# A change to a kernel

A Trainium2 kernel in Tile. Each change is traced through the code before it is run; then its result is given, and at the end why.

## The inputs

From the reference program:

~~~python
D_MODEL = 1024
BATCH = 1
SEQ = 512
DEPTH = 2
MEM_LEN = 256
BRANCH_WIDTH = D_MODEL // 2
N_BRANCH = 4
RWKV_HEAD_DIM = 64
RWKV_HEADS = BRANCH_WIDTH // RWKV_HEAD_DIM
RWKV_LORA = 64
RWKV_GN_EPS = 64e-5
MLA_NOPE = 64
MLA_ROPE = 32
MLA_V = 64
MLA_HEADS = BRANCH_WIDTH // MLA_V
MLA_Q_LORA = 3 * D_MODEL // 8
MLA_KV_LORA = D_MODEL // 4
ROPE_THETA = 10000.0
Q_BLOCK = 128
CONV_KERNEL = 31
XATTN_HEADS = 4
XATTN_HEAD_DIM = BRANCH_WIDTH // XATTN_HEADS
DEEPNORM_ALPHA = (2.0 * DEPTH) ** 0.25
DEEPNORM_BETA = (8.0 * DEPTH) ** -0.25
LN_EPS = 1e-5
RMS_EPS = 1e-6
MASK_VALUE = -1e30
RWKV_SHIFT_COLS = 3 * BRANCH_WIDTH + 2 * RWKV_LORA
SPLIT_SIZES = (
    RWKV_SHIFT_COLS, BRANCH_WIDTH,
    MLA_Q_LORA, MLA_KV_LORA, MLA_ROPE, BRANCH_WIDTH,
    2 * BRANCH_WIDTH, BRANCH_WIDTH,
    BRANCH_WIDTH, BRANCH_WIDTH,
    N_BRANCH * D_MODEL,
)
SPLIT_POINTS = tuple(int(s) for s in np.cumsum(SPLIT_SIZES)[:-1])
IN_COLS = int(sum(SPLIT_SIZES))
~~~

The reference program's inputs, by name, type and shape:

~~~text
x: float32 [1, 512, 1024]
mem: float32 [1, 256, 1024]
positions: int32 [1, 512]
w_in: float32 [2, 1024, 10016]
b_gate: float32 [2, 4, 1024]
rwkv_mu: float32 [2, 1664]
rwkv_w0: float32 [2, 512]
rwkv_w2: float32 [2, 64, 512]
rwkv_a0: float32 [2, 512]
rwkv_a2: float32 [2, 64, 512]
rwkv_k_k: float32 [2, 512]
rwkv_k_a: float32 [2, 512]
rwkv_r_k: float32 [2, 8, 64]
rwkv_lnx_g: float32 [2, 512]
rwkv_lnx_b: float32 [2, 512]
mla_q_norm: float32 [2, 384]
mla_w_uq: float32 [2, 384, 768]
mla_kv_norm: float32 [2, 256]
mla_w_ukv: float32 [2, 256, 1024]
conv_w: float32 [2, 31, 512]
conv_b: float32 [2, 512]
conv_ln_g: float32 [2, 512]
conv_ln_b: float32 [2, 512]
xattn_w_mem_kv: float32 [2, 1024, 1024]
w_o_branch: float32 [2, 4, 512, 1024]
w_out: float32 [2, 1024, 1024]
ln_g: float32 [2, 1024]
ln_b: float32 [2, 1024]
~~~

## The kernel

This version passes the check below. Parts that the changes do not touch are left out, as marked.

~~~python
import math
from contextlib import ExitStack
import numpy as np
import concourse.bass as bass
import concourse.tile as tile
from concourse import mybir
from concourse._compat import with_exitstack
F32 = mybir.dt.float32
F32R = mybir.dt.float32r
BF16 = mybir.dt.bfloat16
I32 = mybir.dt.int32
U8 = mybir.dt.uint8
# ... lines 13 to 54 left out
class Plan:
# ... lines 56 to 69 left out
        self.slots = {}
# ... lines 71 to 98 left out
    def slot(self, key, bufs, name):
        q = self.slots.setdefault(key, [])
        q.append(name)
        if len(q) > bufs:
# ... lines 103 to 159 left out
class Engine:
    def __init__(self, plan, eng, key):
        self.plan, self.eng, self.key = plan, eng, key
    def __getattr__(self, name):
        f = getattr(self.eng, name)
        def call(*a, **k):
# ... lines 166 to 168 left out
            for d in (o if name in ("activation", "copy") or self.key == "POOL" else i).shape[1:]:
# ... lines 170 to 189 left out
class Space:
    def __init__(self, plan, pool, bufs):
        self.plan, self.pool, self.bufs, self.live = plan, pool, bufs, 0
    def take(self, shape, name, n=1, how="pe"):
        while self.live > self.bufs - n:
            yield lambda: self.live <= self.bufs - n
        self.live += n
        ts = [self.tile(shape, F32, "ps", name + "x" * i) for i in range(n)]
# ... lines 198 to 202 left out
    def tile(self, shape, dt, tag, name, bufs=None):
        t = self.pool.tile(shape, dt, tag=tag, name=name, **({} if bufs is None else {"bufs": bufs}))
        self.plan.slot((id(self.pool), tag), bufs or self.bufs, t.tensor.name)
        return t
@with_exitstack
def trunk_kernel(ctx: ExitStack, tc: tile.TileContext, A, out, dbg=None):
    nc = tc.nc
    plan = Plan(tc.keep_in_program_order)
    V, S, G = Engine(plan, nc.vector, "DVE"), Engine(plan, nc.scalar, "ACT"), Engine(plan, nc.gpsimd, "POOL")
# ... lines 212 to 237 left out
    def pool(bufs, **k):
        return Space(plan, ctx.enter_context(tc.tile_pool(bufs=bufs, **k)), bufs)
    cp = pool(1, name="cp")
    xp = pool(8, name="xp")
    wp = pool(WH, name="wp")
    up = ctx.enter_context(tc.tile_pool(name="up", bufs=U_SLOTS))
    sp = pool(2, name="sp")
    dp = ctx.enter_context(tc.tile_pool(name="dp", bufs=1, space=DRAM))
    pp = pool(2, name="pp", space=PSUM)
    pa = pool(2, name="pa", space=PSUM)
    pg = Space(plan, None, 0)
    bank = [None, 0]
    def banks(bufs):
        if bank[0]:
            bank[0].close()
        bank[0] = ExitStack()
        bank[1] += 1
        pg.pool = bank[0].enter_context(tc.tile_pool(name=f"pg{bank[1]}", bufs=bufs, space=PSUM, reuse_waits="tile"))
        pg.bufs = bufs
    banks(4)
    def u(name, cols=512, dt=F32, p=128):
        return up.tile([p, cols], dt, tag="u", name=name)
    def st(name, cols, bufs=8, dt=F32):
        return sp.tile([128, cols], dt, tag=f"st{cols}", name=name, bufs=bufs)
    def dump(name, ap):
        if dbg and name in dbg:
            DMA(dbg[name], ap)
    cst = cp.tile([128, NCST], F32, tag="cst", name="cst")
    def cc(n):
        return cst[:, CCOL[n][0]:CCOL[n][1]]
    ident, bones2 = cc("ident"), cc("bones2")
    reset = cp.tile([128, 256], BF16, tag="reset", name="reset")
    G.memset(reset, 1.0)
    G.memset(reset[:, 0:256:64], 0.0)
    idb = cp.tile([128, 128], BF16, tag="idb", name="idb")
    bones = cp.tile([128, 128], F32R, tag="bones", name="bones")
    causal = cp.tile([128, 128], BF16, tag="causal", name="causal")
    scr = [[dp.tile([64 * (n + 1), 256], F32, tag=f"scr{n}{i}", name=f"scr{n}{i}").rearrange("a b -> (a b)") for n in range(2)] for i in range(2)]
    zero = cp.tile([128, 64], F32, tag="zero", name="zero")
    G.memset(zero, 0.0)
    mhalf = cp.tile([128, 8], F32, tag="mhalf", name="mhalf")
    G.memset(mhalf, -0.5)
    tsh = cp.tile([128, 512], F32, tag="tsh", name="tsh")
    G.memset(tsh[:, 0:1], 0.0)
# ... lines 282 to 290 stand in the diff
        DMA(once, A["once"])
        pi = cp.tile([128, 4], I32, tag="pos", name="pos")
        DMA(pi, A["pos"])
        def run():
            V.tensor_copy(idb, ident)
            V.tensor_copy(bones, once[:, 0:128])
            V.tensor_copy(causal, once[:, 128:256])
            yield
        plan.spawn(run(), plan.done[once.tensor.name][0])
        plan.spawn(rotary(pi, once[:, 256:272]), plan.done[pi.tensor.name][0])
    def params(l):
        prm = cp.tile([128, NP], F32, tag="prm", name=f"prm{l}", bufs=2)
        DMA(prm, A["prm"][l])
        plan.due(prm)
        yield
        h = prm[:, PCOL["w0"]:]
        V.tensor_scalar(out=h, in0=h, scalar1=0.5, scalar2=None, op0=ALU.mult)
        g = PCOL["cln_g"]
        hp = cp.tile([128, 8], F32, tag="hprm", name=f"hprm{l}", bufs=2)
        V.tensor_scalar(out=hp, in0=prm[:, g:g + 8], scalar1=0.5, scalar2=None, op0=ALU.mult)
        om = cp.tile([128, 17], F32, tag="om", name=f"om{l}", bufs=2)
        V.tensor_scalar(out=om[:, 0:13], in0=prm[:, 0:13], scalar1=-1.0, scalar2=1.0, op0=ALU.mult, op1=ALU.add)
        ka = PCOL["k_a"]
        V.tensor_scalar(out=om[:, 13:17], in0=prm[:, ka:ka + 4], scalar1=-1.0, scalar2=1.0, op0=ALU.mult, op1=ALU.add)
        PRM[l] = prm, hp, om
    cos = cp.tile([128, 4, 16], F32, tag="cos", name="cos")
    sin = cp.tile([128, 4, 16], F32, tag="sin", name="sin")
    angles = []
    def rotary(pi, invf):
        pf = cp.tile([128, 4], F32, tag="posf", name="posf")
        V.tensor_copy(pf, pi)
        ang, n = u("ang", 64), u("nrot", 64)
        V.tensor_tensor(
            out=ang.rearrange("p (a b) -> p a b", a=4),
            in0=pf.unsqueeze(2).to_broadcast([128, 4, 16]),
            in1=invf.unsqueeze(1).to_broadcast([128, 4, 16]), op=ALU.mult)
        magic = 1.5 * 2.0 ** 23
        V.tensor_scalar(out=n, in0=ang, scalar1=1.0 / (2.0 * math.pi), scalar2=magic, op0=ALU.mult, op1=ALU.add)
        V.tensor_scalar(out=n, in0=n, scalar1=magic, scalar2=None, op0=ALU.subtract)
        rest = 2.0 * math.pi
        for p in (6.0, 0.28125, 15.0 / 8192.0, 27.0 / 2 ** 18, None):
            piece = rest if p is None else p
            rest -= piece
            V.scalar_tensor_tensor(out=ang, in0=n, scalar=-piece, in1=ang, op0=ALU.mult, op1=ALU.add)
            yield
        V.tensor_scalar(out=ang, in0=ang, scalar1=3.1415925, scalar2=-3.1415925, op0=ALU.min, op1=ALU.max)
        S.activation(sin.rearrange("p a b -> p (a b)"), ang, AF.Sin)
        V.scalar_tensor_tensor(out=n, in0=ang, scalar=-1.0, in1=ang, op0=ALU.mult, op1=ALU.max)
        V.tensor_scalar(out=n, in0=n, scalar1=-1.0, scalar2=math.pi / 2, op0=ALU.mult, op1=ALU.add)
        S.activation(cos.rearrange("p a b -> p (a b)"), n, AF.Sin)
        angles.append(True)
    def split(dst_h, dst_l, src):
        S.copy(dst_h, src)
        yield
        V.tensor_tensor(out=dst_l, in0=src, in1=dst_h.bitcast(F32), op=ALU.subtract)
    wlive = {"raw": 0, "hl": 0}
    def weights(name, src, parts, last=False):
        wlive["raw"] += 1
        cols = sum(parts)
        raw = wp.tile([128, 1024], F32, tag="wr", name=name, bufs=WR)[:, 0:cols]
# ... lines 351 to 383 left out
        ps = pp.tile([128, cols], F32, tag="pp", name="ps_" + name)
# ... lines 385 to 395 left out
    def wide(get, ps, lhs, wait=None):
# ... lines 397 to 422 left out
    def rstd_of(dst, src, scale, eps):
        n = src.shape[-1]
        if isinstance(scale, float):
            G.tensor_scalar(out=dst, in0=src, scalar1=scale, scalar2=eps, op0=ALU.mult, op1=ALU.add)
        else:
            G.tensor_tensor(out=dst, in0=src, in1=scale, op=ALU.mult)
            G.tensor_scalar(out=dst, in0=dst, scalar1=1.0, scalar2=eps, op0=ALU.mult, op1=ALU.add)
        G.tensor_tensor(out=dst, in0=dst, in1=mhalf[:, 0:n], op=ALU.pow)
# ... lines 431 to 437 left out
    def open_phase(name):
        phase[0] = ExitStack()
        return Space(plan, phase[0].enter_context(tc.tile_pool(name=name, bufs=1, reuse_waits="tile")), 1)
# ... lines 441 to 481 left out
    def layer_items(l):
        items = []
        L = {}
# ... lines 485 to 494 left out
        def ch_item(i, name, after, ready=None, picked=None):
# ... lines 496 to 516 left out
                        plan.due(x0[k])
                        yield
                        h = xp.tile([128, 512], F32R, tag="xh", name=f"xh{k}_0")
                        lo = xp.tile([128, 512], F32R, tag="xl", name=f"xl{k}_0")
                        yield from split(h, lo, x0[k])
                        X[0].append((h, lo))
                plan.spawn(splits())
                def later():
                    yield from params(0)
                    constants()
                    plan.t = 24000.0
                    yield
                    yield from load(lambda n: u(n, 512, F32R))
                plan.spawn(later(), 10000.0)
            yield
        def begin_rwkv(get):
            yield lambda: "mla" in L
            banks(2)
            L["rp"] = open_phase(f"rp{l}")
            lh, ll, lx = ([L["rp"].tile([128, 512], F32R, tag=n + x, name=n + x + t_) for x in "wa"] for n in ("lh", "ll", "lx"))
            L["lora"] = list(zip(lh, ll, lx))
            L["blk"] = [L["rp"].tile([64] + n, F32, tag=x, name=x + t_) for x, n in (("W", [16, 16]), ("ZT", [2, 16, 16]), ("tmpW", [56]))]
            raws = [u(f"raw{x}" + t_) for x in "wa"]
            for h in range(2):
                for half in HALF:
                    DMA(raws[h][half], A["w2a2"][l, HALF[h]])
            def parts():
                for h in range(2):
                    plan.due(raws[h])
                    yield
                    yield from split(lh[h], ll[h], raws[h])
            plan.spawn(parts())
        def mix(i, ps, dst):
            S.activation(tsh[:, 1:512], ps[:, 0:511], AF.Copy, scale=pr("mu", i))
            V.scalar_tensor_tensor(out=dst, in0=ps, scalar=PRM[l][2][:, i:i + 1], in1=tsh, op0=ALU.mult, op1=ALU.add)
        def wlal(ps):
            x = u("lora" + t_)
            mix(12, ps, x)
            S.activation(x[0:64], x[0:64], AF.Tanh)
            for h in range(2):
                m = L["lora"][h][2]
                S.copy(m[HALF[h]], x[HALF[h]])
# ... lines 559 to 565 stand in the diff
            return ap.rearrange("p (a b) w -> p b a w", b=2)
        def by2(ap):
            return ap.rearrange("p (a b) w -> p a b w", a=2)
        def both(ap):
            return ap.rearrange("p s (c w) -> p (s c) w", w=64)
        def rwkv_unit(j0, hf, rkv):
            t = f"_{l}_{j0}_{hf}"
            un = j0 + hf
            cs = slice(256 * hf, 256 * hf + 256)
            rr, kr, vr = ([x[n][:, cs] for x in rkv] for n in "rkv")
            js = list(enumerate((j0, j0 + 1)))
            om = PRM[l][2]
            bm = cc("bm")
            def rk(tag, shape, name=None, dt=F32, bufs=1):
                return L["rp"].tile([128] + shape, dt, tag=tag, name=(name or tag) + t, bufs=bufs)
            yield lambda: L["mids"] == un
            th, ta = rk("s0", [2, 256], "th"), rk("s1", [2, 256], "ta")
            for s, j in js:
                z, = yield from pa.take([128, 2, 256], f"zw{s}" + t)
                for i, (h, lo, x) in enumerate(L["lora"]):
                    MM(z[:, i, :], h[:, 128 * j:128 * j + 128], x[:, cs], start=True, stop=False)
                    MM(z[:, i, :], lo[:, 128 * j:128 * j + 128], x[:, cs], start=False, stop=True)
                yield
                S.activation(th[:, s], z[:, 0, :], AF.Tanh, scale=0.5, bias=hp("w0", j))
                S.activation(ta[:, s], z[:, 1, :], AF.Tanh, scale=0.5, bias=hp("a0", j))
                pa.free()
            S.activation(th, th, AF.Copy, scale=KAPPA, bias=KAPPA)
            yield
            cum, kk, sq = rk("s2", [2, 256], "cum"), rk("s3", [2, 256], "kk"), rk("s5", [2, 256], "sq")
            for s, j in js:
                V.tensor_tensor_scan(out=cum[:, s], data0=reset, data1=th[:, s], initial=0.0, op0=ALU.mult, op1=ALU.add)
# ... lines 597 to 604 stand in the diff
            V.scalar_tensor_tensor(out=bt, in0=ta, scalar=1.0, in1=kk, op0=ALU.add, op1=ALU.mult)
            V.scalar_tensor_tensor(out=bt, in0=bt, scalar=0.5, in1=E, op0=ALU.mult, op1=ALU.mult)
            for s, j in js:
                S.activation(w[:, s], ta[:, s], AF.Identity, scale=hp("k_a", j), bias=om[:, 13 + j:14 + j])
            yield
            AR = rk("AR", [2, 4, 2, 64])
            V.scalar_tensor_tensor(out=AR.rearrange("p s c m w -> p (s c) m w")[:, :, 0, :], in0=both(kk), scalar=-1.0, in1=D[:, :, 0:64], op0=ALU.mult, op1=ALU.mult)
            for s in SUB:
                V.tensor_tensor(out=AR[:, s, :, 1, :], in0=rr[s].rearrange("p (c w) -> p c w", c=4), in1=D[:, 4 * s:4 * s + 4, 1:65], op=ALU.mult)
            yield
            for s in SUB:
                V.tensor_tensor(out=w[:, s], in0=w[:, s], in1=kr[s], op=ALU.mult)
            V.tensor_tensor(out=kt, in0=w, in1=E, op=ALU.mult)
            yield
            g0, g1 = yield from pg.take([128, 2, 512], "g" + t, 2, "small")
            for s in SUB:
                for cp, c2, h in quads:
                    c = 2 * cp + c2
                    MM(g0[HALF[c2], h, 128 * s + 64 * cp:128 * s + 64 * cp + 64], bt[HALF[h], s, 64 * c:64 * c + 64], AR[HALF[h], s, c, 0], start=True, stop=True, four=True)
            for s in SUB:
                for cp, c2, h in quads:
                    c = 2 * cp + c2
                    MM(g0[HALF[c2], h, 256 + 2 * s + cp:257 + 2 * s + cp], sq[HALF[h], s, 64 * c:64 * c + 64], bones2[HALF[h], h:h + 1], start=True, stop=True, four=True)
            gvs = [g1[:, :, 256 * s:256 * s + 256].rearrange("p h (a w) -> p h a w", a=2) for s in SUB]
            for s in SUB:
                for cp, c2, h in quads:
                    c = 2 * cp + c2
                    MM(gvs[s][HALF[c2], h, cp], kt[HALF[h], s, 64 * c:64 * c + 64], AR[HALF[h], s, c].rearrange("p m w -> p (m w)"), start=True, stop=True, four=True)
            yield
            s1, rn = st("s1" + t, 8), rk("rn", [2, 4], bufs=2)
            V.tensor_scalar(out=s1.rearrange("p (a b) -> p a b", a=2), in0=g0[:, :, 256:260], scalar1=1e-24, scalar2=None, op0=ALU.max)
# ... lines 636 to 649 stand in the diff
            V.tensor_tensor(out=Mc, in0=Mc, in1=cc("m16").unsqueeze(1).to_broadcast([128, 8, 16]), op=ALU.mult)
            d1, d2 = scr[un % 2]
            W, ZT, tmp = L["blk"]
            zt = []
            def substitution():
                plan.due(Mc)
                yield
                DMA(d1.rearrange("(c p t) -> p c t", c=8, t=16), Mc)
                plan.due(d1)
                yield
                DMA(W.rearrange("p a b -> p (a b)"), d1.rearrange("(q e) -> q e", q=64), "W" + t)
                plan.done[W.tensor.name] = plan.done["W" + t]
                plan.due(W)
                yield
                zz = ZT[:, 0]
                G.tensor_scalar(out=zz, in0=W, scalar1=1.0, scalar2=0.0, op0=ALU.mult, op1=ALU.add)
                G.memset(zz.rearrange("p a b -> p (a b)")[:, 0:256:17], 1.0)
                for q in range(1, 15):
                    n = 15 - q
                    o = tmp[:, 0:q * n].rearrange("p (a b) -> p a b", a=q)
                    G.tensor_tensor(out=o, in0=zz[:, 0:q, q:q + 1].to_broadcast([64, q, n]),
                                    in1=W[:, q:q + 1, q + 1:16].to_broadcast([64, q, n]), op=ALU.mult)
                    G.tensor_tensor(out=zz[:, 0:q, q + 1:16], in0=zz[:, 0:q, q + 1:16], in1=o, op=ALU.add)
                    if q % 2:
                        yield
                G.tensor_scalar(out=ZT[:, 1], in0=zz.rearrange("p a b -> p b a"), scalar1=1.0, scalar2=0.0, op0=ALU.mult, op1=ALU.add)
                plan.due(ZT)
                yield
                DMA(d2.rearrange("(z q e) -> q z e", z=2, q=64), ZT.rearrange("p z a b -> p z (a b)"))
                plan.due(d2)
                yield
                zc, tc_, zq = (L["rp"].tile([128, 8, 16], F32, tag=n, name=n + t) for n in ("zc", "tc", "zq"))
                dz, dt = (d2[8 * 128 * 16 * i:8 * 128 * 16 * (i + 1)] for i in range(2))
                DMA(tc_, dt.rearrange("(e p t) -> p e t", e=8, t=16))
                d4 = dz.rearrange("(s h c p t) -> s h p c t", s=2, h=2, c=4, t=16)
                for s in SUB:
                    for h in range(2):
                        DMA(zc[HALF[h], 4 * s:4 * s + 4], d4[s, h])
                DMA(zq, dz.rearrange("(e p t) -> p e t", e=8, t=16))
                zt.extend((zc, tc_, zq))
                L["subs"] += 1
            plan.spawn(substitution())
            NQ = [rk(f"s{2 + s}", [4, 2, 64], f"NQ{s}") for s in SUB]
            mask = cst[:, CCOL["mstr"][0]:CCOL["minc"][1]]
            for s in SUB:
                yield "slack"
                V.tensor_tensor(out=NQ[s].rearrange("p (h a) m w -> p h a (m w)", h=2), in0=gvs[s],
                                in1=mask.unsqueeze(1).unsqueeze(1).to_broadcast([128, 2, 2, 128]), op=ALU.mult)
            pg.free()
            rbh, rbl = rk("s0", [2, 256], "rbh", F32R), rk("s1", [2, 256], "rbl", F32R)
            for s, j in js:
                yield "slack"
                V.scalar_tensor_tensor(out=w[:, s], in0=rr[s], scalar=pr("r_k", j), in1=w[:, s], op0=ALU.mult, op1=ALU.mult)
            S.copy(rbh, w)
            yield "slack"
            V.tensor_tensor(out=M8, in0=M8, in1=cc("moff").unsqueeze(1).to_broadcast([128, 8, 64]), op=ALU.mult)
            yield "slack"
            V.tensor_tensor(out=rbl, in0=w, in1=rbh.bitcast(F32), op=ALU.subtract)
            yield
            bo, = yield from pa.take([128, 512], "bo" + t)
            MM(bo, bones, rbl.rearrange("p s w -> p (s w)"), start=True, stop=False)
            MM(bo, bones, rbh.rearrange("p s w -> p (s w)"), start=False, stop=True)
            yield
            for s, j in js:
                yield "slack"
                if hf == 0:
                    L["yr"][j] = rkv[s]["r"]
                V.tensor_tensor(out=rr[s], in0=bo[:, 256 * s:256 * s + 256], in1=vr[s], op=ALU.mult)
            pa.free()
            BP = [rk(f"s{s}", [4, 128], f"BP{s}") for s in SUB]
            def tokens(n, src, dst):
                ps, = yield from pa.take([128, 512], f"tk{n}" + t)
                for s in SUB:
                    for cp in range(2):
                        TR(ps[:, 256 * s + 128 * cp:256 * s + 128 * cp + 128], src[s][:, 128 * cp:128 * cp + 128])
                yield
                dst = dst()
                for s in SUB:
                    S.copy(by2(dst[s]), ps[:, 256 * s:256 * s + 256].rearrange("p (a h w) -> p h a w", a=2, h=2))
                pa.free()
                return dst
            def place(tag, name):
                x = rk(tag, [2, 4, 64], name)
# ... lines 733 to 739 stand in the diff
            T, Q, Zd = (rk(n, [2, 4, 64]) for n in "TQZ")
            V.tensor_tensor(out=T.rearrange("p s c (b t) -> p (s c) b t", b=4), in0=tc_.unsqueeze(2).to_broadcast([128, 8, 4, 16]),
                            in1=bm.unsqueeze(1).unsqueeze(3).to_broadcast([128, 8, 4, 16]), op=ALU.mult)
            for x, src in ((Zd, zc), (Q, zq)):
# ... lines 744 to 749 stand in the diff
                for s in SUB:
                    for cp, c2, h in quads:
                        MM(x0[HALF[h], q, s, c2, cp], a[HALF[c2], s, 2 * h + cp], b[HALF[c2], s, 2 * h + cp], start=True, stop=True, four=True)
            one = [ident[half, half] for half in HALF]
            for s in SUB:
                for cp, c2, h in quads:
                    c = 2 * cp + c2
                    MM(y0[HALF[c2], 0, s, h, cp], bt[HALF[h], s, 64 * c:64 * c + 64], AR[HALF[h], s, c, 1], start=True, stop=True, four=True)
                for cp, c2, h in quads:
                    MM(y0[HALF[h ^ cp], 1, s, h, c2], AR[HALF[h], s, 2 * cp + c2, 0], one[h], start=True, stop=True, four=True)
            yield
            P, PT = rk("T", [2, 4, 64], "P"), rk("PT", [2, 4, 64])
            for s in SUB:
                S.copy(chunks(P[:, s]), x0[:, 0, s])
                V.tensor_copy(chunks(PT[:, s]), x0[:, 1, s])
            pg.free()
            def others():
                yield
                for s in SUB:
                    S.copy(by2(RA[s])[:, :, :, 64:128], y0[:, 1, s].rearrange("p h c w -> p c h w"))
                    V.tensor_tensor(out=by2(BP[s])[:, :, :, 64:128], in0=y0[:, 0, s],
                                    in1=cc("minc").unsqueeze(1).unsqueeze(1).to_broadcast([128, 2, 2, 64]), op=ALU.mult)
                pg.free()
                vt.extend((yield from tokens(2, vr, lambda: place("bt", "vt"))))
            vt = []
            RA = [rk(f"s{4 + s}", [4, 128], f"RA{s}") for s in SUB]
            L["read"] += hf
            plan.spawn(others())
            yield
            x1, = yield from pg.take([128, 2, 512], "x1" + t, 1, "small")
            x1 = x1.rearrange("p h (q s w) -> p q s h w", q=2, s=2)
            for q, a, b in ((0, P, Zd), (1, PT, P)):
                for s in SUB:
                    for cp, c2, h in quads:
                        MM(x1[HALF[c2], q, s, h, 64 * cp:64 * cp + 64], a[HALF[h], s, 2 * cp + c2], b[HALF[h], s, 2 * cp + c2], start=True, stop=True, four=True)
            yield
            PP, QQ = rk("T", [2, 4, 64], "PP"), rk("PT", [2, 4, 64], "QQ")
            hw = "p s (h a) w -> p s h (a w)"
            V.tensor_tensor(out=QQ.rearrange(hw, h=2), in0=x1[:, 0], in1=Q.rearrange(hw, h=2), op=ALU.add)
            V.tensor_tensor(out=PP.rearrange(hw, h=2), in0=x1[:, 1], in1=cc("id2").unsqueeze(1).unsqueeze(1).to_broadcast([128, 2, 2, 128]), op=ALU.add)
            pg.free()
            yield
            yield lambda: vt
            x2, = yield from pg.take([128, 2, 512], "x2" + t, 1, "small")
            x2 = x2.rearrange("p c (q s a w) -> p q s c a w", q=2, s=2, a=2)
            for s in SUB:
                for cp, c2, h in quads:
                    MM(x2[HALF[h], 0, s, c2, cp], PP[HALF[c2], s, 2 * h + cp], QQ[HALF[c2], s, 2 * h + cp], start=True, stop=True, four=True)
            for s in SUB:
                for cp, c2, h in quads:
                    MM(x2[HALF[h ^ cp], 1, s, c2, h], NQ[s][HALF[c2], 2 * h + cp, 0], vt[s][HALF[c2], 2 * h + cp], start=True, stop=True, four=True)
            yield
            Z = rk("Z", [2, 4, 64], "Zi")
            for s in SUB:
                S.copy(chunks(Z[:, s]), x2[:, 0, s])
                V.tensor_copy(by2(RA[s])[:, :, :, 0:64], x2[:, 1, s])
            pg.free()
            yield
            va, = yield from pg.take([128, 2, 512], "va" + t, 1, "small")
            va = va.rearrange("p h (s a w) -> p s h a w", s=2, a=2)
            for s in SUB:
                for cp, c2, h in quads:
                    MM(va[HALF[c2], s, h ^ cp, cp], Z[HALF[h ^ cp], s, 2 * cp + c2], RA[s][HALF[h ^ cp], 2 * c2 + h], start=True, stop=True, four=True)
            yield
            VA = [rk(f"s{4 + s}", [4, 128], f"VA{s}") for s in SUB]
            for s in SUB:
# ... lines 816 to 821 stand in the diff
                for cp, c2, h in quads:
                    MM(gb[s][HALF[h], c2, cp], VA[s][HALF[c2], 2 * (h ^ cp) + cp, 64:128], BP[s][HALF[c2], 2 * h + cp], start=True, stop=True, four=True)
                for cp in range(2):
                    for first in (True, False):
                        for c2 in range(2):
                            for h in range(2):
                                e = 2 * h + cp
                                x, y = (bk1[s][:, e], vt[s][:, e]) if first else (BP[s][:, e, 0:64], VA[s][:, 2 * (h ^ cp) + cp, 0:64])
                                MM(hh[s][HALF[h], c2, cp], x[HALF[c2]], y[HALF[c2]], start=first, stop=not first, four=True)
                for h in range(2):
                    for first in (True, False):
                        for cp in range(2):
                            for c2 in range(2):
                                e = 2 * h + cp
# ... lines 836 to 851 stand in the diff
                if hf == 0 and c == 0:
                    states.append([H[:, s, 0] for s in SUB])
                elif hf == 0 or c < 3:
                    ps, = yield from pa.take([128, 2, 64], f"w{c}" + t, 1, "small")
                    for s in SUB:
# ... lines 857 to 865 stand in the diff
            for s, j in js:
                state[j] = states[-1][s]
            ps, = yield from pg.take([128, 2, 512], "yb" + t, 1, "small")
            yp = ps[:, :, 0:256].rearrange("p h (s a w) -> p s h a w", s=2, a=2)
            for s in SUB:
# ... lines 871 to 879 stand in the diff
            bs, mv = rk("gs", [48]), rk("gm", [16])
            y8 = yb.rearrange("p s e w -> p (s e) w")
            for e in range(8):
                if e % 2 == 0:
                    yield "slack"
                V.bn_stats(bs[:, 6 * e:6 * e + 6], y8[:, e])
            yield "slack"
            for e in range(8):
                V.bn_aggr(mv[:, 2 * e:2 * e + 2], bs[:, 6 * e:6 * e + 6])
            rs = st("gr" + t, 8)
            rstd_of(rs, mv.rearrange("p (e s) -> p e s", s=2)[:, :, 1], 1.0, GN_EPS)
            yield
            mr = st("mr" + t, 8)
            V.scalar_tensor_tensor(out=mr, in0=mv.rearrange("p (e s) -> p e s", s=2)[:, :, 0], scalar=-1.0, in1=rs, op0=ALU.mult, op1=ALU.mult)
            yield
            for e in range(8):
                S.activation(y8[:, e], y8[:, e], AF.Identity, scale=rs[:, e:e + 1], bias=mr[:, e:e + 1])
            ps, = yield from pa.take([128, 512], "ty" + t)
            plan.due(yb)
            yield "pe"
            for a in range(4):
                TR(ps[:, 128 * a:128 * a + 128], y8[:, 2 * a:2 * a + 2].rearrange("p e w -> p (e w)"))
            yield
            for s, j in js:
                yield "slack"
                for a in range(2):
                    src = ps[:, 256 * s + 128 * a:256 * s + 128 * a + 128].rearrange("p (c w) -> p c w", c=2)
                    o = rr[s].rearrange("p (b a w) -> p b a w", b=2, a=2)[:, :, a]
                    if a:
                        src = src[:, ::-1]
                    V.scalar_tensor_tensor(out=o, in0=src, scalar=pr("lnx_g", j), in1=o, op0=ALU.mult, op1=ALU.add)
            pa.free()
            yield
            L["units"] += 1
            if L["units"] == 4:
                close_phase()
                banks(4)
                L["rwkv"] = True
        def room():
            return min(adds[0:8]) > 0
        rkv = [{} for _ in range(4)]
        def rkv_items(j):
            def take(n, i):
                def after(ps):
                    d = u(f"{n}{j}" + t_)
                    mix(4 * i + j, ps, d)
                    rkv[j][n] = d
                    if n == "v" and j % 2:
                        for hf in range(2):
                            plan.spawn(rwkv_unit(j - 1, hf, rkv[j - 1:j + 1]))
                return after
            for i, n in enumerate("rkv"):
                ch_item(4 * i + j, f"{n}{j}", take(n, i), lambda: "lora" in L and (j < 2 or L["read"] or room()))
        cacc = [None] * 4
        L["vals"] = L["glus"] = 0
        L["nacc"], L["taps"] = 0, [0] * 4
        yconv = []
        def taps(i, hpad):
            a = u(f"cacc{i}" + t_)
            V.tensor_scalar(out=a, in0=hpad[:, 0:512], scalar1=hp("conv_w", 31 * i), scalar2=pr("conv_b", i), op0=ALU.mult, op1=ALU.add)
            yield
            for k in range(1, 31):
                V.scalar_tensor_tensor(out=a, in0=hpad[:, k:k + 512], scalar=hp("conv_w", 31 * i + k), in1=a, op0=ALU.mult, op1=ALU.add)
                L["taps"][i] = k
                yield "slack"
            cacc[i] = a
# ... lines 946 to 948 left out
        def conv_norm():
# ... lines 950 to 967 left out
            for i in range(4):
# ... lines 969 to 976 left out
                V.tensor_scalar(out=z, in0=ps, scalar1=pr("cln_g", i), scalar2=pr("cln_b", i), op0=ALU.mult, op1=ALU.add)
                pa.free()
                V.scalar_tensor_tensor(out=z, in0=t, scalar=1.0, in1=z, op0=ALU.add, op1=ALU.mult)
                yconv.append(z)
                yield
        def conv_items(i):
# ... lines 983 to 987 left out
            def val(ps):
                hpad = hpads[i % 2]
                V.scalar_tensor_tensor(out=hpad[:, 30:542], in0=d["t"], scalar=1.0, in1=ps, op0=ALU.add, op1=ALU.mult)
# ... lines 991 to 1003 left out
        def xhead(h, q):
# ... lines 1005 to 1007 left out
            for tp in range(2):
                ps, = yield from pa.take([128, 2, 256], f"xs{h}{tp}" + t_)
                P = u(f"xP{h}{tp}" + t_)
# ... lines 1011 to 1019 left out
            PT = []
            for mb in range(2):
# ... lines 1022 to 1030 left out
                PT.append(p)
            yield
            ps, = yield from pa.take([128, 512], f"xo{h}" + t_)
            for mb in range(2):
                mm3(ps, *(x[:, 128 * h:128 * h + 128] for x in vm[mb]), *PT[mb], mb == 0, mb == 1)
            yield
            y = u(f"xy{h}" + t_)
            S.copy(y, ps)
# ... lines 1039 to 1048 left out
        def m(name, cols, tag, bufs, p=128, dt=F32):
            return L["mp"].tile([p, cols], dt, tag=tag, name=name, bufs=bufs)
        def rope(x1, x2, ts, bc):
# ... lines 1052 to 1054 left out
            V.tensor_tensor(out=x2, in0=ts[2], in1=ts[3], op=ALU.add)
        def lat_item(nb):
            def run(get):
# ... lines 1058 to 1080 left out
                for tb in range(4):
                    if nb == 0:
                        S.copy(latq[tb][:, 0:336], ps[tb])
                        pg.free()
                    else:
                        V.tensor_copy(latk[tb][:, 0:256], ps[tb][:, 48:304])
                        S.copy(latq[tb][:, 336:384], ps[tb][:, 0:48])
                        S.copy(L["kpe"][:, 32 * tb:32 * tb + 32], ps[tb][:, 304:336])
# ... lines 1089 to 1095 left out
        def key_rotary():
            kpe, ts = L["kpe"], u("rk" + t_, 256)
# ... lines 1098 to 1164 left out
        def latent_items():
# ... lines 1166 to 1173 left out
            def values(get):
                vtok.extend(m(f"v{tb}" + t_, 512, "lk", 4) for tb in range(4))
                return token_blocks(get, range(3, 5), "pv", 512, lambda tb, ps: S.copy(vtok[tb], ps))
            item([(A["w_v"][l], (512, 512))], values, lambda: len(latT) == 5)
            for hh in range(4):
                pair_item(hh)
        def query_rotary(qp):
            for tp in range(2):
# ... lines 1182 to 1185 left out
                rope(q4[:, :, :, 0:16], q4[:, :, :, 16:32], ts,
                     lambda f: f[:, 2 * tp:2 * tp + 2, :].unsqueeze(2).to_broadcast([128, 2, 8, 16]))
# ... lines 1188 to 1199 left out
        def pair_item(hh):
            def run(get):
# ... lines 1202 to 1204 left out
                qT = [(m(f"qT{hh}{h}" + t_, 512, "lq", 4, 96, F32R),
                       m(f"qTl{hh}{h}" + t_, 512, "qo", 1, 96, F32R) if hh % 2 > h else
                       u(f"qTl{hh}{h}" + t_, 512, F32R, 96) if hh % 2 else m(f"qTl{hh}{h}" + t_, 512, "qp", 2, 96, F32R)) for h in range(2)]
                kT = [L["kT"][2 * (hh % 2) + h] for h in range(2)]
                for h in range(2):
                    r = 64 * (hh % 2) + 32 * h
                    for x, y in zip(qT[h], qpe[hh // 2]):
                        DMA(x[64:96].bitcast(F32), y[r:r + 32].bitcast(F32), f"qTpe{hh}{h}" + t_)
                for w, ks, T, n, s in ((wq, range(3), qT, "q", MSCALE), (wk, range(3, 5), kT, "k", 1.0)):
                    ps = pp.tile([128, 512], F32, tag="pp", name=f"p{n}{hh}" + t_)
# ... lines 1215 to 1219 left out
                    plan.spawn(heads(T, ps, n, s, there))
                plan.spawn(pair(hh, qT, kT, there))
            item([(A["w_qk"][l, hh], (384, 256))], run,
                 lambda: len(latT) == 5 and len(qpe) > hh // 2 and len(vtok) == 4 and L["pairs"] >= hh - 1 and MEM[l] is not None)
        def heads(T, ps, n, s, there):
# ... lines 1225 to 1229 left out
            for i, x in enumerate(parts):
                for h in range(2):
                    y = T[h][i]
                    DMA(y[0:64].bitcast(F32), x[HALF[h]].bitcast(F32), f"{n}{i}{h}" + y.tensor.name)
                    there.append(f"{n}{i}{h}" + y.tensor.name)
        def pair(hh, qT, kT, there):
            yield lambda: L["turn"] == hh and len(there) == 8
            mo, = yield from pg.take([128, 512], f"mo{hh}" + t_)
            plan.t = max(plan.t, *(plan.done[x][0] for x in there + [f"qTpe{hh}1" + t_]))
            yield
            left = [2]
            for i in range(4):
                if i % 2 == 0:
                    two, done = {}, []
                for h in range(2):
# ... lines 1245 to 1247 left out
                    plan.spawn(mla_block(hh, h, i, (qT[h], kT[h]), mo, two, done, left))
                    yield
            L["turn"] += 1
        def mla_block(hh, h, i, T, mo, two, done, left):
            n = 128 * i + 128
            dg = slice(128 * i, n)
            q = f"{hh}{h}{i}" + t_
            ps, = yield from pg.take([128, n], "ms" + q)
            mm3(ps, *(x[:, dg] for x in T[0]), *(x[:, 0:n] for x in T[1]), True, False)
            MM(ps[:, dg], idb, causal, start=False, stop=True)
            yield
            P = m("mP" + q, 512, "mP", 3)[:, 0:n]
# ... lines 1260 to 1272 left out
            if i > 1:
                PT = m("mPT" + q, 512, "mPT", 4)
            else:
                if h not in two:
                    two[h] = m("mPT" + q, 512, "mPT", 4)
                PT = two[h][:, 128 * i:]
            PT = two[h, i] = PT[:, 0:n]
            S.copy(PT, ps)
# ... lines 1281 to 1286 left out
            for b in (i - i % 2, i - i % 2 + 1):
                for kb in range(b + 1):
                    for half in range(2):
                        MM(mo[HALF[half], 128 * b:128 * b + 128], vtok[kb][:, 128 * hh + 64 * half:128 * hh + 64 * half + 64],
                           two[half, b][:, 128 * kb:128 * kb + 128], start=kb == 0, stop=kb == b)
            left[0] -= 1
            if left[0] == 0:
                L["pairs"] += 1
                yield
                yo = u(f"mo{hh}" + t_)
                S.copy(yo, mo)
# ... lines 1298 to 1306 left out
        def gate_items(n, base, name, ready, ys, res, op):
            for i in range(4):
                def after(ps, i=i):
# ... lines 1310 to 1312 left out
                    V.scalar_tensor_tensor(out=g, in0=t, scalar=1.0, in1=ps, op0=ALU.add, op1=ALU.mult)
# ... lines 1314 to 1332 left out
        def merge_items(n, ys):
            for d2 in range(4):
# ... lines 1335 to 1340 left out
                def run(get, d2=d2):
                    wo, ts = [], []
                    for b in range(2):
# ... lines 1344 to 1360 left out
                        if merged[d] is None:
                            mg = u(f"merged{d}" + t_)
                            merged[d] = mg
                            V.scalar_tensor_tensor(out=mg, in0=t, scalar=1.0, in1=ps, op0=ALU.add, op1=ALU.mult)
                        else:
                            mt = sp.tile([128, 512], F32, tag="mt", name=f"mt{n}{d}" + t_)
                            V.scalar_tensor_tensor(out=mt, in0=t, scalar=1.0, in1=ps, op0=ALU.add, op1=ALU.mult)
                            V.tensor_tensor(out=merged[d], in0=merged[d], in1=mt, op=ALU.add)
# ... lines 1369 to 1382 left out
        def bias(i, y, g):
            V.scalar_tensor_tensor(out=y, in0=y, scalar=pr("lnx_b", i), in1=g, op0=ALU.add, op1=ALU.mult)
        Y = [[None] * 4 for _ in range(4)]
        E = {}
        def end_items():
# ... lines 1388 to 1391 left out
            def start(get):
# ... lines 1393 to 1400 left out
                def affine(ll):
                    res = []
                    for n in ("ln_g", "ln_b"):
                        for i in range(2):
                            b = ep.tile([128, 512], F32, tag=f"{n}{i}{ll}", name=f"{n}{i}_{ll}" + t_)
                            DMA(b, A[n][ll, 512 * i:512 * i + 512].unsqueeze(0).to_broadcast([128, 512]))
# ... lines 1407 to 1409 left out
                if l:
                    ab = affine(l - 1)
                    def residual():
                        for i in range(zn):
                            for tb in range(4):
# ... lines 1415 to 1418 left out
                                V.tensor_tensor(out=z, in0=z, in1=b, op=ALU.add)
# ... lines 1420 to 1459 left out
            def out_after(tb, ps, col):
                w = min(ps.shape[1], zw)
                for c in range(col, col + ps.shape[1], w):
# ... lines 1463 to 1466 left out
                    V.tensor_tensor(out=zs, in0=zs, in1=ps[:, c - col:c - col + w], op=ALU.add)
# ... lines 1468 to 1507 left out
            def norm(tb):
# ... lines 1509 to 1516 left out
                if last:
# ... lines 1518 to 1521 left out
                    V.scalar_tensor_tensor(out=y, in0=y, scalar=rs, in1=b, op0=ALU.mult, op1=ALU.add)
                    plan.spawn(store(tb, 0))
                    for i, eng in ((3, G), (1, V), (2, V)):
                        y, g, b = z[tb][i], cut(E["ab"][:2], i), cut(E["ab"][2:], i)
                        eng.tensor_tensor(out=y, in0=y, in1=g, op=ALU.mult)
                        eng.tensor_tensor(out=y, in0=y, in1=b, op=ALU.add)
# ... lines 1528 to 1539 left out
                for k in range(8):
# ... lines 1541 to 1551 left out
                    S.copy(h, f)
# ... lines 1553 to 1591 left out
        gate_items(0, CH_RG, "rg", lambda i: L["units"] >= 2 + i // 2 * 2, L["yr"], Y[0], bias)
# ... lines 1593 to 1597 left out
        items, todo, held, runs = list(items), [], [], []
# ... lines 1599 to 1652 left out
def _chan(a):
    return a.reshape(-1, 128).T
# ... lines 1655 to 1673 left out
def layout(x, mem, positions, w_in, b_gate, rwkv_mu, rwkv_w0, rwkv_w2, rwkv_a0, rwkv_a2, rwkv_k_k, rwkv_k_a,
           rwkv_r_k, rwkv_lnx_g, rwkv_lnx_b, mla_q_norm, mla_w_uq, mla_kv_norm, mla_w_ukv, conv_w, conv_b,
           conv_ln_g, conv_ln_b, xattn_w_mem_kv, w_o_branch, w_out, ln_g, ln_b):
    L = LAYERS
    a = {}
    a["xT"] = _pk(x[0].T)
    a["xtok"] = x[0].reshape(4, 128, DM).transpose(1, 0, 2)
    a["memT"] = _pk(mem[0].T).reshape(128, 2048)
    a["pos"] = positions[0].reshape(4, 128).T
# ... lines 1683 to 1707 left out
    for l in range(L):
        p = {
# ... lines 1710 to 1714 left out
            "conv_w": conv_w[l].T.reshape(4, 128, 31).transpose(1, 0, 2).reshape(128, 124),
# ... lines 1716 to 1733 left out
~~~

## The check

Each version is built for the chip and then run in the instruction-level simulator with its race detector on. The run must end, and the outputs must be finite and agree with the reference within bounds. A version can fail by a data race, a semaphore race, a deadlock, NaN or inf, wrong values, a read of memory that it has not written, or a refusal by the build. The simulator fills memory that was never written with NaN and refuses most reads of bytes that still belong to an earlier tile. Tile gives a tile its slot at its first write; tiles of one tag take their slots in the order in which the code first writes them, while other ready work may be reordered; a deadlock over slots is found when the kernel is built.

## Change 1, to the kernel above

~~~diff
--- before.py
+++ after.py
@@ -282,9 +282,6 @@
     hpads = [cp.tile([128, 542], F32, tag=f"hpad{i}", name=f"hpad{i}") for i in range(2)]
     for t in hpads:
         G.memset(t[:, 0:30], 0.0)
-    dpads = [cp.tile([128, 8, 65], F32, tag=f"dpad{i}", name=f"dpad{i}") for i in range(2)]
-    for t in dpads:
-        G.memset(t[:, :, 0:1], 1.0)
     def constants():
         DMA(cst, A["cst"])
         once = u("once", 272)
@@ -559,7 +556,7 @@
                 V.tensor_tensor(out=m[HALF[1 - h]], in0=x[HALF[h]], in1=m.bitcast(F32)[HALF[h]], op=ALU.subtract)
         state = [None] * 4
         L["yr"] = [None] * 4
-        L["units"] = L["chains"] = L["mids"] = L["subs"] = L["read"] = 0
+        L["units"] = L["chains"] = L["mids"] = L["subs"] = L["read"] = L["fronts"] = 0
         quads = [(cp, c2, h) for cp in range(2) for c2 in range(2) for h in range(2)]
         SUB = range(2)
         def chunks(ap):
@@ -597,8 +594,11 @@
                 S.activation(sq[:, s], kr[s], AF.Square, scale=pr("k_k", j))
                 S.activation(kk[:, s], kr[s], AF.Copy, scale=pr("k_k", j))
             yield
-            D = dpads[un % 2]
+            D = rk("M", [8, 65], "D")
+            G.memset(D[:, :, 0:1], 1.0)
             S.activation(D[:, :, 1:65], both(cum), AF.Exp, scale=-1.0)
+            dl = rk("dl", [8, 1], bufs=2)
+            S.copy(dl, D[:, :, 64:65])
             E = rk("s0", [2, 256], "E")
             S.activation(E, cum, AF.Exp)
             bt, kt, w = rk("bt", [2, 256]), rk("kt", [2, 256]), rk("s4", [2, 256], "w")
@@ -636,14 +636,14 @@
             s1 = s1.rearrange("p (h s c) -> p s h c", h=2, s=2)
             V.reciprocal(rn[:, :, 0:4:2], s1[:, :, :, 0])
             V.reciprocal(rn[:, :, 1:4:2], s1[:, :, ::-1, 1])
-            M = rk("M", [2, 4, 64])
+            M = rk("M", [8, 65]).rearrange("p c w -> p (c w)")[:, 0:512].rearrange("p (s c w) -> p s c w", s=2, c=4)
             gm = g0[:, :, 0:256].rearrange("p h (s c w) -> p s h c w", s=2, c=2)
             for cp in range(2):
                 V.tensor_tensor(out=M.rearrange("p s (a b) w -> p s a b w", b=2)[:, :, :, cp], in0=gm[:, :, ::-1, 1] if cp else gm[:, :, :, 0],
                                 in1=rn[:, :, cp:4:2].unsqueeze(3).to_broadcast([128, 2, 2, 64]), op=ALU.mult)
             pg.free()
             M8 = M.rearrange("p s c w -> p (s c) w")
-            Mc = rk("Mc", [8, 16])
+            Mc = rk("zc", [8, 16], "Mc")
             V.tensor_scalar(out=Mc, in0=M8[:, :, 0:16], scalar1=bm[:, 0:1], scalar2=None, op0=ALU.mult)
             for b in range(1, 4):
                 V.scalar_tensor_tensor(out=Mc, in0=M8[:, :, 16 * b:16 * b + 16], scalar=bm[:, b:b + 1], in1=Mc, op0=ALU.mult, op1=ALU.add)
@@ -733,7 +733,7 @@
                 return [x[:, s] for s in SUB]
             yield from tokens(0, [bt[:, s] for s in SUB], lambda: [x[:, :, 0:64] for x in BP])
             bk1 = yield from tokens(1, [kt[:, s] for s in SUB], lambda: place("kt", "bk1"))
-            yield lambda: L["subs"] > un and L["chains"] == un
+            yield lambda: L["subs"] > un
             zc, tc_, zq = zt
             plan.due(zc, tc_, zq)
             yield
@@ -744,6 +744,7 @@
                 for b in range(4):
                     S.activation(x.rearrange("p s c (b t) -> p (s c) b t", b=4)[:, :, b], src, AF.Copy, scale=bm[:, b:b + 1])
             yield
+            L["fronts"] += 1
             x0, y0 = yield from pg.take([128, 2, 512], "x0" + t, 2, "small")
             x0, y0 = (x.rearrange("p c (q s a w) -> p q s c a w", q=2, s=2, a=2) for x in (x0, y0))
             for q, a, b in ((0, M, T), (1, T, M)):
@@ -816,6 +817,7 @@
                 V.tensor_tensor(out=by2(VA[s]), in0=va[:, s], in1=rn[:, s].rearrange("p (h a) -> p h a", h=2).unsqueeze(3).to_broadcast([128, 2, 2, 128]), op=ALU.mult)
             pg.free()
             yield
+            yield lambda: L["chains"] == un
             gbs = yield from pg.take([128, 2, 512], "gb" + t, 2, "small")
             gb, hh, y0 = ([x[:, :, a:b].rearrange("p c (a w) -> p c a w", a=2) for x in gbs] for a, b in ((0, 256), (256, 384), (384, 512)))
             for s in SUB:
@@ -836,16 +838,16 @@
                                 x, y = (NQ[s][:, e, 1], vt[s][:, e]) if first else (BP[s][:, e, 64:128], VA[s][:, 2 * (h ^ cp) + cp, 0:64])
                                 MM(y0[s][HALF[c2 ^ cp], c2, h], x[HALF[c2]], y[HALF[c2]], start=first, stop=not first, four=True)
             yield
-            Gs, H, B, Y0 = (rk(tag, [2, 4, 64], n) for tag, n in (("T", "Gs"), ("Q", "H"), ("Z", "B"), ("PT", "Y0")))
+            Gs, H, B, Y0 = (rk(tag, [2, 4, 64], n) for tag, n in ((n, n) for n in ("Gs", "H", "B", "Y0")))
             for s in SUB:
-                V.tensor_tensor(out=by2(H[:, s]), in0=hh[s], in1=chunks(D[:, 4 * s:4 * s + 4, 64:65]).to_broadcast([128, 2, 2, 64]), op=ALU.mult)
+                V.tensor_tensor(out=by2(H[:, s]), in0=hh[s], in1=chunks(dl[:, 4 * s:4 * s + 4]).to_broadcast([128, 2, 2, 64]), op=ALU.mult)
                 V.tensor_tensor(out=by2(Gs[:, s]), in0=gb[s][:, :, :, 0:64], in1=cc("id2")[:, 0:64].unsqueeze(1).unsqueeze(1).to_broadcast([128, 2, 2, 64]), op=ALU.add)
                 S.copy(by2(Y0[:, s]), y0[s])
             for s in SUB:
                 V.tensor_tensor(out=by2(B[:, s]), in0=gb[s][:, :, :, 64:128], in1=chunks(AR[:, s, :, 1, :]), op=ALU.add)
             pg.free(2)
             L["mids"] += 1
-            yield
+            yield lambda: L["chains"] == un and (un == 3 or L["fronts"] > un + 1)
             states = [[zero, zero] if hf == 0 else [state[j] for s, j in js]]
             for c in range(4):
                 e = 2 * (c % 2) + c // 2
@@ -857,9 +859,9 @@
                         for half in HALF:
                             MM(ps[half, s], Gs[half, s, e], states[c][s][half], start=True, stop=True)
                     yield
-                    s1 = rk("S", [2, 64], f"S{c}", bufs=6)
+                    s1 = rk("S", [2, 64], f"S{c}", bufs=4)
                     for s in SUB:
-                        V.scalar_tensor_tensor(out=s1[:, s], in0=ps[:, s], scalar=D[:, 4 * s + c, 64:65], in1=H[:, s, e], op0=ALU.mult, op1=ALU.add)
+                        V.scalar_tensor_tensor(out=s1[:, s], in0=ps[:, s], scalar=dl[:, 4 * s + c], in1=H[:, s, e], op0=ALU.mult, op1=ALU.add)
                     pa.free()
                     states.append([s1[:, s] for s in SUB])
                     yield
@@ -871,9 +873,9 @@
                 for cp, c2, h in quads:
                     MM(yp[HALF[c2 ^ cp], s, h, c2], B[HALF[h], s, 2 * c2 + cp], states[2 * cp + c2][s][HALF[h]], start=True, stop=True, four=True)
             yield
-            yb = rk("yb", [2, 4, 64])
+            yb = Y0
             for s in SUB:
-                V.tensor_tensor(out=chunks(yb[:, s]), in0=yp[:, s], in1=chunks(Y0[:, s]), op=ALU.add)
+                V.tensor_tensor(out=chunks(yb[:, s]), in0=yp[:, s], in1=chunks(yb[:, s]), op=ALU.add)
             pg.free()
             L["chains"] += 1
             yield
~~~

### Trace

1. Hunks in diff order.
- `dpads` and their memsets leave pool `cp`.
- `L["fronts"]` is added.
- `D` becomes `rk("M", [8, 65], "D")`, tag `M`, one slot, with its own `G.memset`. `dl` `[128, 8, 1]` is new, two slots, copied from `D[:, :, 64:65]`.
- `M` becomes a 512-column view of an `[8, 65]` tile of tag `M`. `Mc` moves to tag `zc`.
- The wait `L["chains"] == un` leaves the front. `L["fronts"] += 1` stands before `x0`, and the chains wait returns before `gb`.
- `Gs, H, B, Y0` leave tags T, Q, Z, PT for tags of their own. `dl` replaces the D column. After `mids` there is a wait on `chains` and `fronts`.
- Tag `S` has 4 slots, not 6. `yb` is now `Y0`, updated in place.

2. Does every byte of D have a writer? `G.memset(D[:, :, 0:1], 1.0)` writes column 0, and the Exp writes columns 1 to 64. AR reads 0:64 and 1:65, and `dl` reads 64. All are covered. The memset has an SBUF output, which GpSimd may write. The next tile of tag M is written after the AR reads in the code, so D's last access precedes M's first write. The flat view 0:512 of 520 columns gives 2x4x64, and both `tensor_tensor` writes (cp 0 and 1) fill it. The next unit's D follows `mids`, long after the `x0` matmuls that read M. This closes.

3. Is `dl` legal and live? `dl[:, 4*s:4*s+4]` is `[128, 4, 1]`, and `chunks` gives `[128, 2, 2, 1]`, which broadcasts to 64. `dl[:, 4*s+c]` is `[128, 1]`, a valid pointer scalar. Unit 2's `dl` needs `mids == 2`. Unit 1 reaches `mids` only after `chains == 1`, so unit 0's `dl` has been read for the last time. Two slots suffice.

4. Mc in tag `zc`: Mc's last reader is the DMA to `d1`, and `zc`'s first write is a DMA after the round trip through `d1` and `d2`. Both are `[128, 8, 16]`. Unit 1's Mc comes after unit 0's Zd activations. This closes.

5. Does the crossed wait make a cycle? Unit 0 after `mids = 1` needs `fronts > 1`. Unit 1 needs `mids == 1` and `subs > 1`, then sets `fronts = 2` without any wait on chains. Unit 1 then waits for `chains == 1` before `gb`, while unit 0 runs its chain. Unit 1 itself needs `fronts > 2`, hence unit 2, which needs rkv items 2 and 3. Their predicate accepts `L["read"]`, raised by unit 1 before its `gb`. Unit 3 is exempt. No cycle appears in these counters. The item queue is left out, so its order cannot be checked.

6. Tags during the overlap: unit 0 parked after `mids` holds Gs, H, B, Y0 and `dl`. Unit 1's front takes T, Q, Z, PT and s0 to s5, whose unit-0 readers were all emitted before `mids`. Unit 1's Gs, H and B come after `chains == 1`, raised below unit 0's last use of Gs, H (a state at c = 0) and B. These three close.

7. PSUM: pg has two banks. Unit 0 takes one for `yb` and unit 1 takes one at a time for x1, x2 and va. `gb` takes two only after the chains wait, holding none. `live` gates each take, and holders free without needing the other unit. This closes.

8. Tag S with 4 slots: unit 0 writes S1, S2, S3, and unit 1 writes S0, S1, S2 while S3 of unit 0 stays alive as its start. At unit 1's second write the old S1 and S2 are past their readers in the `yb` matmuls. The live maximum is 4, which closes.

9. Space: rp gains 4 x 2048 + 64 + 32 = 8288 bytes and loses 2048 (yb) + 512 (Mc) + 1024 (S) = 3584, net +4704. cp loses 4160. The growth is 544 bytes, small, and the total cannot be formed.

10. `yb = Y0`: who still uses the tile after the new wait opens? The in-place add has identical input and output patterns, so its values hold. But `L["chains"] += 1` stands directly after it, and the uses go on: `V.bn_stats(..., y8[:, e])` with several `yield "slack"`, then `S.activation(y8[:, e], y8[:, e], ...)` after the rstd and `mr` steps, then `TR(... y8 ...)` after `pa.take` and `yield "pe"`. Is unit 1 kept from writing its own Y0 in that time? Its only gate is `yield lambda: L["chains"] == un`, which opens at `chains += 1`. It then takes two pg slots, free after `pg.free()`, emits the 16 gb, 32 hh and 32 y0 matmuls, yields once, and emits `S.copy(by2(Y0[:, s]), y0[s])`. Tag `Y0` has one slot.

11. Compare the code before. `yb` had its own tag, and its next first write stood at the end of unit 1's own chain, behind three state steps and a pg slot for `yb`. Y0 itself died at the add, before `chains` rose. The old order therefore gave the tail a full chain of time. The new one gives it a single matmul stage against about eight yields, five of them "slack".

12. What happens if unit 1's copy is emitted first? The new Y0 needs the slot of the old one, released only after unit 0's transposes. Those need unit 0's ACTIVATEs on `y8`, which stand behind the new copy in code order on the same engine. The Trainium skill's PSUM page says the ScalarE queue is strict FIFO. The plan is built with `tc.keep_in_program_order`, so the ACTIVATEs would not pass the copy: copy waits for transpose, transpose for ACTIVATE, ACTIVATE for copy. That is a cycle over a slot, found at build.

13. Is that emission order certain? The resume rule of Plan and the treatment of "slack" are left out. The tail needs eight `bn_stats`, eight `bn_aggr`, three GpSimd or Vector small steps and eight ACTIVATEs with pointer scale and bias. The Trainium skill's ScalarE page gives 186 ns plus about 93 ns per pointer operand plus 0.833 ns per element, so about 0.4 µs each at 64 elements, less overlap, near 2.5 µs for eight. Eighty small matmuls over tiles can finish in a few microseconds. The tail also competes with convolution taps on Vector. Unit 1 may still be in its x stages when unit 0's chain ends, which would save the order in one unit. Three handovers (0 to 1, 1 to 2, 2 to 3) in each of two layers must all come out well.

14. Weighing: D, M, `dl`, Mc, S and the crossed counters close. Tile tracks accesses, so a race or stale value is unlikely. The open place is tag `Y0`, whose one slot is still in use by the group norm when `chains` admits the next unit's first write. No printed wait covers it, and the next write is one stage away. If any handover is emitted in that order the build finds a slot deadlock. The forecast is a deadlock, with real doubt because the emission times are not printed.

Verdict before the run: it deadlocks (chance of passing: 47 in 100).

### Result

The version deadlocked.

~~~text
DeadlockException: Deadlock detected!
Tile w73_5377 (needed by I-5378, InstDMACopy from kernel.py::237) is waiting for a slot of tag 'wr' of pool 'wp' (bufs=2); all of that tag's slots are held by w71_5258, w72_5311.
Tile Y0_0_0_1_5239 (needed by I-5242, InstTensorCopy from kernel.py::188) is waiting for a slot of tag 'Y0' of pool 'rp0' (bufs=1); all of that tag's slots are held by Y0_0_0_0_4261.
If the tiles on a line above must be live at the same time, raise bufs= for their tag or give some of them another tag.
  line 1732, in kernel: with tile.TileContext(nc) as tc:
~~~

## Trying a fix

Steps 10 and 12 found this fault: Y0_0_0_1_5239, first written by I-5242, waits for the one slot (bufs=1) of tag Y0 in rp0, held by Y0_0_0_0_4261. The 'wr' line, w73 behind w71 and w72, is likely a consequence. The gate before gb must await `units`.

~~~diff
--- before.py
+++ after.py
@@ -818,5 +818,5 @@
             pg.free()
             yield
-            yield lambda: L["chains"] == un
+            yield lambda: L["units"] == un
             gbs = yield from pg.take([128, 2, 512], "gb" + t, 2, "small")
             gb, hh, y0 = ([x[:, :, a:b].rearrange("p c (a w) -> p c a w", a=2) for x in gbs] for a, b in ((0, 256), (256, 384), (384, 512)))
~~~

`units` rises only after the previous unit's transposes out of `y8` are emitted, so the next Y0 copy follows every use of the old tile. The waiting unit holds no pg or pa bank, and the tail needs only pa, so the gate closes no cycle. No space is added. The risk left is the item order in left-out lines: unit 1's chain needs unit 2's front, and that cycle could have been hidden. The pass is more likely than not. Chance of passing: 76 in 100.

The patched version passed the check.

The run confirms that the `units` gate removes the slot cycle, and with it the likely guess at the 'wr' line; the patched version was not run on a chip. The patch cures the fault but orders more than needed: all 80 matmuls before the Y0 copy now wait, and they wait also for the steps after the last `TR`. It gives up the overlap of one unit's group norm with the next unit's gb stage.

## Why change 1 failed

With one slot, the next tile's first write must not be emitted ahead of a use of the tile before it that the kept order holds behind that write. That comes from Tile's slot rule together with the kept program order, and an alias such as `yb = Y0` moves that last use. Before the change the add was the last use of Y0, and `chains` rose after it; `yb` had a tag of its own, whose next first write stood at the end of the next unit's chain.

On a chip. The build stops while the instructions are being ordered, so no program exists and nothing reaches a chip.

The trace in hindsight. The forecast was right, and by the real cause, found in steps 10 to 12. Step 7 is false in "pg has two banks": `banks(2)` gives two slots, and `[128, 2, 512]` in F32 is 4096 bytes, two 2 KiB banks each, so four banks. Its list also leaves out the two slots that unit 1 takes for `x0` and `y0` right after it raises `fronts`, while unit 0's chain may run; both are freed without need of unit 0, so its conclusion stands. Step 11's "about eight yields" holds: after `chains` rises there are eight before the ACTIVATEs and nine before the transposes, five of them "slack", without any inside `pa.take`. Step 13's "near 2.5 µs" recounts to about 2.75: 8 x 0.425 less 7 x 0.093. The byte sums of step 9 and the 80 matmuls of step 10 hold. Step 13 rested on the left-out resume rule of `Plan`; the result settles that doubt at the first handover, unit 0 to unit 1 of layer 0. Step 5's open question, the item queue, produced no cycle in the run of the patched version.

To carry over. When a result is written in place into a one-slot tile that used to die at that point, follow every later use of the new alias and check that the counter admitting the next writer of the tag rises after the last of them, or that no use left behind that writer is held up by it.
